# A change to a kernel

A Trainium2 kernel in raw Bass. Each change is traced through the code before it is run; then its result is given, and at the end why.

## The inputs

From the reference program:

~~~python
D_MODEL = 1024
BATCH = 1
SEQ = 512
DEPTH = 1
HEAD_DIM = 64
A_HEADS = 8
A_WIDTH = A_HEADS * HEAD_DIM
DECAY_LORA = 64
ICLR_LORA = 64
GATE_LORA = 160
GN_EPS = 64e-5
B_HEADS = 8
B_WIDTH = B_HEADS * HEAD_DIM
MOBA_BLOCK = 256
MOBA_TOP_K = 3
MOBA_Q_CHUNK = 16
FFN_HIDDEN = ((8 * D_MODEL // 3 + 255) // 256) * 256
RMS_EPS = 1e-6
SHIFT_WIDTH = 3 * A_WIDTH + DECAY_LORA + ICLR_LORA + GATE_LORA
PROJ_WIDTH = SHIFT_WIDTH + 3 * B_WIDTH + 2 * D_MODEL
kernel_name = "hybrid_rwkv7_moba_gated_block"
_drawn_inputs = setup_inputs
def setup_inputs(seed: int = 0) -> dict:
    key = jax.random.key(seed)
    ks = jax.random.split(key, 22)
    L = DEPTH
    f32 = jnp.float32
    def nrm(k, shape, scale):
        return jax.random.normal(k, shape, f32) * scale
    return {
        "x": nrm(ks[0], (BATCH, SEQ, D_MODEL), 1.0),
        "norm_mix_g": 1.0 + nrm(ks[1], (L, D_MODEL), 0.02),
        "w_in": nrm(ks[2], (L, D_MODEL, PROJ_WIDTH), D_MODEL ** -0.5),
        "mu_shift": jax.random.uniform(ks[3], (L, SHIFT_WIDTH), f32),
        "w0": jax.random.uniform(ks[4], (L, A_WIDTH), f32, -6.0, 0.0),
        "w_decay_up": nrm(ks[5], (L, DECAY_LORA, A_WIDTH), 0.5 * DECAY_LORA ** -0.5),
        "a0": nrm(ks[6], (L, A_WIDTH), 0.5),
        "w_iclr_up": nrm(ks[7], (L, ICLR_LORA, A_WIDTH), ICLR_LORA ** -0.5),
        "w_gate_up": nrm(ks[8], (L, GATE_LORA, A_WIDTH), GATE_LORA ** -0.5),
        "k_k": 0.85 + nrm(ks[9], (L, A_WIDTH), 0.05),
        "k_a": 1.0 + nrm(ks[10], (L, A_WIDTH), 0.05),
        "r_k": nrm(ks[11], (L, A_HEADS, HEAD_DIM), 0.1),
        "ln_x_w": 1.0 + nrm(ks[12], (L, A_WIDTH), 0.02),
        "ln_x_b": nrm(ks[13], (L, A_WIDTH), 0.02),
        "w_up_a": nrm(ks[14], (L, A_WIDTH, D_MODEL), A_WIDTH ** -0.5),
        "w_up_b": nrm(ks[15], (L, B_WIDTH, D_MODEL), B_WIDTH ** -0.5),
        "w_o": nrm(ks[16], (L, D_MODEL, D_MODEL), D_MODEL ** -0.5),
        "norm_ffn_g": 1.0 + nrm(ks[17], (L, D_MODEL), 0.02),
        "w_ffn_in": nrm(ks[18], (L, D_MODEL, 2 * FFN_HIDDEN), D_MODEL ** -0.5),
        "w_ffn_out": nrm(ks[19], (L, FFN_HIDDEN, D_MODEL), FFN_HIDDEN ** -0.5),
        "norm_final_g": 1.0 + nrm(ks[20], (D_MODEL,), 0.02),
    }
def setup_inputs(seed=0):
    import zlib
    import numpy as np
    out = dict(_drawn_inputs(seed))
    spreads = {}
    factors = {'norm_mix_g': 3.801,
     'w_decay_up': 7.212,
     'k_k': 27.079,
     'k_a': 3.041,
     'ln_x_w': 61.998,
     'ln_x_b': 59.278,
     'norm_ffn_g': 11.659,
     'norm_final_g': 8.763}
    for name, (base, spread) in spreads.items():
        noise = np.random.default_rng([zlib.crc32(name.encode()), seed]).standard_normal(out[name].shape)
        drawn = base * np.exp(spread * noise) if base else spread * noise
        out[name] = __import__('jax').numpy.asarray(drawn.astype(out[name].dtype))
    for name, factor in factors.items():
        out[name] = (out[name] * factor).astype(out[name].dtype)
    return out
~~~

## The kernel

This version passes the check below. Parts that the changes do not touch are left out, as marked.

~~~python
from contextlib import ExitStack
import concourse.bass as bass
from concourse import mybir
F32 = mybir.dt.float32
F32R = mybir.dt.float32r
U32 = mybir.dt.uint32
ALU = mybir.AluOpType
ACT = mybir.ActivationFunctionType
AX = mybir.AxisListType
P = 128
D = 1024
T = 512
KD = D // P
TT = T // P
# ... lines 15 to 19 left out
GH = GL // 2
F = 2816
FT = F // P
# ... lines 23 to 35 left out
U_RKV = 3
U_VB = 15
U_QK = 19
U_GATE = 27
# ... lines 40 to 47 stand in the diff
LAST_DOWN = 4
RKV_TILE = [4, 5, 6, 7, 0, 1, 2, 3, 8, 9, 10, 11]
VB_BANK = [7, 0, 5, 6]
FILL_BANK = [7, 3]
ROW = 4 * T
NRAW = 2
NSPL = 4
LEAD = 3
PC = {}
# ... lines 57 to 62 left out
def build(nc, x, norm_mix_g, w_in, mu_shift, w0, w_decay_up, a0, w_iclr_up, w_gate_up, k_k, k_a, r_k,
# ... lines 64 to 67 left out
    w_ffn_in, w_ffn_out = w_ffn_in[0], w_ffn_out[0]
    with ExitStack() as ctx:
        at = [(nc.sbuf_base + 31) // 32 * 32]
        def sb(name, shape, dt=F32):
            t = nc.alloc_sbuf_tensor_at(name, shape, dt, offset=at[0])
            n = 4
            for s in shape[1:]:
                n *= s
            at[0] += (n + 31) // 32 * 32
            assert at[0] <= nc.sbuf_usable_end, (name, at[0])
            return t
        def sem(name):
            return ctx.enter_context(nc.semaphore(name))
        PS = ctx.enter_context(nc.psum_tensor("PS", [P, 8, 512], F32))
# ... lines 82 to 89 left out
        ss = sb("ss", [P, 3, TT])
# ... lines 91 to 93 left out
        at[0] = (at[0] + ROW - 1) // ROW * ROW
        hT_hi = sb("hT_hi", [P, KD, T], F32R)
        hT_lo = sb("hT_lo", [P, KD, T], F32R)
        wraw = sb("wraw", [P, NRAW, 1024])
        w_hi = sb("w_hi", [P, NSPL, 1024], F32R)
        w_lo = sb("w_lo", [P, NSPL, 1024], F32R)
        base = at[0]
# ... lines 101 to 104 left out
        at[0] = base
        lmix = sb("lmix", [P, 3, 512])
        assert at[0] <= mixers
        at[0] = base
        stage = sb("stage", [P, 2, NP_, T])
        at[0] = mixers
# ... lines 111 to 115 left out
        at[0] = mixers
# ... lines 117 to 119 left out
        at[0] = mixers
# ... lines 121 to 126 left out
        at[0] = gate_at
# ... lines 128 to 134 left out
        at[0] = lora_at
# ... lines 136 to 151 left out
        at[0] = base
        sq = sb("sq", [P, NP_, T])
        kk = sb("kk", [P, NP_, T])
        at[0] = scratch
        sg = sb("sg", [P, NP_, T])
        X = sb("X", [P, NP_, T])
        at[0] = scratch
        Mfull = sb("Mfull", [P, NP_, 2, TT, P])
        inverse_at = at[0]
        at[0] = scratch
# ... lines 162 to 168 left out
        at[0] = inverse_at
# ... lines 170 to 172 left out
        at[0] = inverse_at
# ... lines 174 to 183 left out
        at[0] = top
        V_b = sb("V_b", [P, TT, AW])
        at[0] = top
        aT = sb("aT", [P, NP_, T])
        at[0] = mixers
# ... lines 189 to 195 left out
        assert at[0] <= gate_at
        at[0] = B_tok_at
        alibi = sb("alibi", [P, 2, T])
        assert at[0] <= kkE_at
        at[0] = kkE_at
        sc = sb("sc", [P, 2, 2, T])
        Pr = sb("Pr", [P, 2, 2, T])
        assert at[0] == Bt_at
        qkT = sb("qkT", [P, 2 * NP_, T])
        at[0] = mixed
        mixT_hi = sb("mixT_hi", [P, KD, T], F32R)
        mixT_lo = sb("mixT_lo", [P, KD, T], F32R)
        gmul = sb("gmul", [P, 2, 2, T])
# ... lines 209 to 221 stand in the diff
        at[0] = base
        xn2 = sb("xn2", [P, TT, D])
        junk2 = sb("junk2", [P, D])
        gffn = sb("gffn", [P, D])
        at[0] = base
# ... lines 227 to 232 left out
        w_lo_ready = sem("w_lo_ready")
        w_used = sem("w_used")
# ... lines 235 to 251 left out
        hlo_ready = sem("hlo_ready")
# ... lines 253 to 348 left out
        x_again = sem("x_again")
        x2_ready = sem("x2_ready")
        sgf_ready = sem("sgf_ready")
        gact_ready = sem("gact_ready")
# ... lines 353 to 358 stand in the diff
        fin_last = sem("fin_last")
        gx_ready = sem("gx_ready")
        half_ms = sem("half_ms")
        out_done = sem("out_done")
# ... lines 363 to 365 left out
        def wide(col, n=P):
            return col.unsqueeze(2).to_broadcast([P, col.shape[1], n])
        def unit_width(u):
            return KD * GH if isinstance(u, int) and u in (U_LORA + 1, U_LORA + 2) else 1024
# ... lines 370 to 377 left out
        def load_param(queue, row, loaded):
            src, name, wdt = row
            o, k = PC[name]
            queue.dma_start(prow[o:o + k, 0:wdt], src.rearrange("(r c) -> r c", c=wdt)).then_inc(loaded, 16)
        block = ctx.enter_context(nc.Block())
        @block.sync
        def _(sp):
            def start_unit(u, fourth):
                slot = fourth % NRAW
                if not isinstance(u, int) or u >= NRAW:
                    sp.wait_ge(w_lo_ready, u - NRAW + 1)
                return slot
            def load_cols(u, fourth, w, c0, n=P, k0=0):
                slot = start_unit(u, fourth)
                dst = wraw[:, slot, 0:8 * n].rearrange("p (k c) -> p k c", k=8)
                src = w.rearrange("(k p) c -> p k c", p=P)
                for h in range(2):
                    sp.dma_start(dst[:, 4 * h:4 * h + 4, :], src[:, 4 * h:4 * h + 4, bass.ds(c0, n)])\
                      .then_inc(w_loaded[slot], 16)
            def load_rows(u, fourth, w, r0):
                slot = start_unit(u, fourth)
                for h in range(2):
                    sp.dma_start(wraw[:, slot, 512 * h:512 * h + 512],
                                 w[bass.ds(r0, P), 512 * h:512 * h + 512]).then_inc(w_loaded[slot], 16)
# ... lines 402 to 480 left out
            with sp.Fori(0, KD // 4) as i:
                for m in range(4):
                    slot = start_unit(U_UP + 4 * i + m, U_UP + m)
                    dst = wraw[:, slot, :].rearrange("p (k c) -> p k c", k=8)
                    for h, w in enumerate((w_up_a, w_up_b)):
                        sp.dma_start(dst[:, 4 * h:4 * h + 4, :],
                                     w.rearrange("(k p) c -> p k c", p=P)[:, :, bass.ds((4 * i + m) * P, P)])\
                          .then_inc(w_loaded[slot], 16)
            for k in range(KD):
                load_rows(U_WO + k, U_WO + k, w_o, P * k)
                if k == 4:
                    sp.wait_ge(gmul_ready, KD + 2)
# ... lines 493 to 510 stand in the diff
                sp.dma_start(outd[:, t, :], fin[:, t, :]).then_inc(out_done, 16)
            t = WO_ORDER[-1]
            sp.wait_ge(fin_ready, TT)
            sp.dma_start(outd[:, t, 0:D // 2], fin[:, t, 0:D // 2]).then_inc(out_done, 16)
            sp.wait_ge(out_done, 16 * (TT + 1))
        @block.gpsimd
        def _(pool):
# ... lines 518 to 533 left out
            pool.memset(ss[:, 2, :], 0.0).then_inc(consts, 1)
# ... lines 535 to 537 left out
            for i in range(2):
                link(pool.affine_select(out=m_si[:, i, :], in_=m_si[:, i, :], compare_op=ALU.is_ge, fill=0.0,
                                        base=i - 1, pattern=[[1, P]], channel_multiplier=-1))
# ... lines 541 to 546 left out
            def exponents(p):
                pool.wait_ge(X_ready, p + 1)
                link(pool.tensor_tensor(by_chunk(X[:, p, :]), by_chunk(X[:, p, :]), wide(x63[:, p, :]), ALU.subtract))
                pool.tensor_tensor(sg[:, p, :], X[:, p, :], sg[:, p, :], ALU.subtract).then_inc(P_ready, 1)
# ... lines 551 to 641 left out
                pool.tensor_scalar(alibi[:, h % 2, :], alibi[:, h % 2, :], 0.25, None, ALU.mult)\
                    .then_inc(alibi_ready, 1)
            with pool.Fori(0, KD // 2) as i:
                for j in range(2):
# ... lines 646 to 651 stand in the diff
                s = fourth % NRAW
                act.wait_ge(w_loaded[s], (u - fourth % NRAW) // NRAW * 32 + 32 if isinstance(u, int)
                            else (u - s) * (32 // NRAW) + 32)
                if not isinstance(u, int) or u >= NSPL:
                    act.wait_ge(w_used, u - NSPL + 1)
                n = unit_width(u)
                act.activation(w_hi[:, fourth % NSPL, 0:n], wraw[:, s, 0:n], ACT.Copy).then_inc(w_hi_ready, 1)
            def squares(src, junk_, which, t, ready, tile=None):
# ... lines 660 to 663 left out
                act.activation(junk_[:], src[:, tile, :], ACT.Square, accum_out=ss[:, which, t:t + 1])\
# ... lines 665 to 687 left out
            def keep_part(u):
                np_ = GH if 0 < u < U_RKV else P
                act.wait_ge(w_used, u + 1)
                if u == 0:
                    act.wait_ge(omu_ready, 1)
                if u < U_RKV:
                    dst, i = lmix[0:np_, u, :], 12 + u
                else:
                    dst, i = rkvT[:, RKV_TILE[u - U_RKV], :], RKV_TILE[u - U_RKV]
                act.activation(dst, PS[0:np_, shift_bank(u), :], ACT.Copy, scale=omu[0:np_, i:i + 1])\
                   .then_inc(tm_ready, 1)
            def lora_inputs():
                act.wait_ge(mixed_ready, U_LORA + 3)
                act.activation(loraT[0:HD, :], lmix[0:HD, 0, :], ACT.Tanh)
                act.activation(loraT[HD:P, :], lmix[HD:P, 0, :], ACT.Copy).then_inc(lora_ready, 1)
                act.activation(gdT[:], lmix[0:GH, 1:3, :], ACT.Sigmoid).then_inc(lora_ready, 1)
# ... lines 704 to 732 left out
            def row_scale(p):
                act.wait_ge(R_ready, p + 1)
                act.activation(rkvT[:, p, :], rkvT[:, p, :], ACT.Copy, scale=pc("r_k", p, 1)).then_inc(r_scaled, 1)
# ... lines 736 to 739 left out
            def tokens(c):
                for i, (dst, bank) in enumerate(((V_tok, 2), (B_tok, 3), (K_tok, 0))[0:3 if c < TT - 1 else 1]):
# ... lines 742 to 745 left out
                    act.activation(dst[:], PS[:, bank, :], ACT.Copy).then_inc(tok_ready, 1)
            def join_32(c, half):
# ... lines 748 to 752 left out
                act.activation(TmT[lo, :, hi], PS[lo, 6 + half, 256:512].rearrange("p (h c) -> p h c", c=QB),
                               ACT.Copy).then_inc(T_ready, 1)
# ... lines 755 to 768 left out
            def gate_out(p):
                if p == 0:
                    act.wait_ge(gate_mm, 1)
                act.activation(gT[:, p, :], PS[:, 1 + p, :], ACT.Copy).then_inc(gate_ready, 1)
# ... lines 773 to 783 left out
            def ya_hi(c):
# ... lines 785 to 788 left out
                act.activation(yaT_hi[:, :, c * P:(c + 1) * P], yT[:], ACT.Copy).then_inc(yahi_ready, 1)
# ... lines 790 to 820 left out
            act.wait_ge(w_used, U_VB + 4)
            act.wait_ge(kp_ready, NP_)
            for t in range(TT):
                act.activation(V_b[:, t, :], PS[:, VB_BANK[t], :], ACT.Copy).then_inc(vb_ready, 1)
            def fill_out(n):
                act.wait_ge(w_used, U_QK + n + 1)
# ... lines 827 to 867 left out
            def ob_hi(p):
                act.wait_ge(pv_mm, TT * (p + 1))
                act.activation(obT_hi[:, p, :], PS[:, 1, :], ACT.Copy).then_inc(obhi_ready, 1)
# ... lines 871 to 885 left out
            def mix_hi(k):
                act.wait_ge(msum_ready, k + 1)
                act.activation(mixT_hi[:, k, :], msum[:, k % 2, :], ACT.Copy).then_inc(mixhi_ready, 1)
            for k in range(KD):
                if k == 1:
                    act.wait_ge(oblo_ready, NP_)
                act.activation(gates[:, KD - 1 - k], gates[:, KD - 1 - k], ACT.Sigmoid).then_inc(sgate_ready, 1)
# ... lines 893 to 902 left out
            def tile_hi(t):
                act.wait_ge(xT_ready, KD + t + 1)
                act.activation(hT_hi[:, :, t * P:(t + 1) * P].rearrange("p (a b) c -> p a b c", a=2),
                               PS[:, 2 * t:2 * t + 2, :].rearrange("p a (b c) -> p a b c", c=P), ACT.Copy)\
# ... lines 907 to 910 left out
            tile_norm(2)
            tile_hi(1)
            split_hi(U_FI + 1, U_FI + 1)
            tile_hi(2)
# ... lines 915 to 936 stand in the diff
                std(2 * TT + n)
            t = WO_ORDER[-1]
            for h in range(2):
                hc = slice(h * D // 2, (h + 1) * D // 2)
# ... lines 941 to 946 left out
            act.activation(fin[:, t, D // 2:D], xg3[:], ACT.Copy, scale=rstd[:, 2, TT - 1:TT]).then_inc(fin_last, 1)
# ... lines 948 to 950 left out
        def _(dve):
# ... lines 952 to 956 left out
            def split_lo(u, fourth):
                s, q = fourth % NRAW, fourth % NSPL
                dve.wait_ge(w_hi_ready, u + 1)
                n = unit_width(u)
                dve.tensor_tensor(w_lo[:, q, 0:n], wraw[:, s, 0:n], w_hi[:, q, 0:n].bitcast(F32), ALU.subtract)\
                   .then_inc(w_lo_ready, 1)
            def mean_square(which, t):
# ... lines 964 to 966 left out
                dve.tensor_scalar(s, s, 1.0 / D, RMS_EPS, ALU.mult, ALU.add).then_inc(ms_ready, 1)
            def norm(src, dst, which, t, tile=None):
# ... lines 969 to 974 left out
                if dst is not None:
                    dve.tensor_scalar(dst[:, tile, :], src[:, tile, :], r, None, ALU.mult).then_inc(xn_ready, 1)
            def h_lo(which, name):
                for k in range(KD):
                    dve.wait_ge(hhi_ready, which * KD + k + 1)
                    dve.scalar_tensor_tensor(out=hT_lo[:, k, :], in0=PS[:, k, :], scalar=pc(name, k, 1),
                                             in1=hT_hi[:, k, :].bitcast(F32), op0=ALU.mult, op1=ALU.subtract)\
                       .then_inc(hlo_ready, 1)
# ... lines 983 to 990 left out
            dve.tensor_scalar(omka[:], pc("k_a"), -1.0, 1.0, ALU.mult, ALU.add).then_inc(omka_ready, 1)
# ... lines 992 to 998 left out
            def shift(u):
                np_ = P
                if u == U_LORA:
                    dst, mu = lmix[:, 0, :], pc("mu_wa")
                elif u < U_RKV:
                    np_ = GH
                    dst, mu = lmix[0:GH, u, :], par[0:GH, PC["mu_g"][0] + u - 1:PC["mu_g"][0] + u]
                else:
                    tile = RKV_TILE[u - U_RKV]
                    dst, mu = rkvT[:, tile, :], pc("mu", tile, 1)
                dve.wait_ge(tm_ready, u + 1)
                dve.scalar_tensor_tensor(out=dst[:, 1:T], in0=PS[0:np_, shift_bank(u), 0:T - 1], scalar=mu,
                                         in1=dst[:, 1:T], op0=ALU.mult, op1=ALU.add).then_inc(mixed_ready, 1)
# ... lines 1012 to 1052 left out
            def scores(c):
                if c == 0:
                    dve.wait_ge(score_zeros, 1)
                for q in range(8):
# ... lines 1057 to 1060 left out
                    dst = (MT_rb if q < 4 else LK_rk)[:, h:h + 2]
                    mask = m_si[:].unsqueeze(1).to_broadcast([P, 2, 2, P])
                    src = cols(q % 4, "p (h k t) -> p h k t", h=2, k=2)
                    dve.copy_predicated(out=dst, mask=mask.bitcast(U32), data=src).then_inc(score_ready, 1)
# ... lines 1065 to 1083 left out
            def state(c):
                src = PS[:, 0, 0:256].rearrange("p (a d) -> p a d", d=HD)
# ... lines 1086 to 1091 left out
                else:
                    dve.tensor_tensor(S_sb[:], src, wide(gg[:, :, c], HD), ALU.mult).then_inc(S_ready, 1)
            def y_centre(c):
# ... lines 1095 to 1100 left out
                dve.scalar_tensor_tensor(out=yc[:].rearrange("p (a b) d -> p a b d", a=2),
                                         in0=wide(ysum[:], HD).rearrange("p (a b) d -> p a b d", a=2),
                                         scalar=-1.0 / HD, in1=y.rearrange("p a (b d) -> p a b d", d=HD),
                                         op0=ALU.mult, op1=ALU.add).then_inc(yc_ready, 1)
            def y_var(c):
                dve.wait_ge(ysq_ready, c + 1)
                link(dve.tensor_reduce(yvar[:], ysq, AX.X, ALU.add))
                dve.tensor_scalar(yvar[:], yvar[:], 1.0 / HD, GN_EPS, ALU.mult, ALU.add).then_inc(yvar_ready, 1)
# ... lines 1109 to 1173 left out
            dve.memset(ss[:, 0, 0:1], 0.0).then_inc(gmul_ready, 2)
# ... lines 1175 to 1196 left out
            def gate_copy(m):
                dve.wait_ge(w_used, U_GATE + m + 1)
# ... lines 1199 to 1217 left out
            def mix_lo(k):
                dve.wait_ge(mixhi_ready, k + 1)
                dve.tensor_tensor(mixT_lo[:, k, :], msum[:, k % 2, :], mixT_hi[:, k, :].bitcast(F32), ALU.subtract)\
                   .then_inc(mixlo_ready, 1)
            for k in range(KD):
                split_lo(U_UP + k + LEAD, U_UP + k + LEAD)
                dve.wait_ge(sgate_ready, k + 1)
                dve.wait_ge(w_used, U_UP + k + 1)
                dve.tensor_tensor(gmul[:, k % 2], gates[:, KD - 1 - k], PS[:, 2 * (k % 2):2 * (k % 2) + 2, :], ALU.mult)\
                   .then_inc(gmul_ready, 1)
                if k:
                    mix_lo(k - 1)
            mix_lo(KD - 1)
# ... lines 1231 to 1236 stand in the diff
                    dve.wait_ge(wo_mm, t + 1)
                else:
                    dve.wait_ge(w_used, U_WO + KD)
                dve.tensor_tensor(x2[:, t, :].rearrange("p (a b) -> p a b", a=2),
                                  x2[:, t, :].rearrange("p (a b) -> p a b", a=2), PS[:, 2 * t:2 * t + 2, :],
                                  ALU.add).then_inc(x2_ready, 1)
# ... lines 1243 to 1247 left out
            def tile_lo(t):
                dve.wait_ge(hhi_ready, KD + t + 1)
                dve.tensor_tensor(hT_lo[:, :, t * P:(t + 1) * P].rearrange("p (a b) c -> p a b c", a=2),
                                  PS[:, 2 * t:2 * t + 2, :].rearrange("p a (b c) -> p a b c", c=P),
                                  hT_hi[:, :, t * P:(t + 1) * P].bitcast(F32).rearrange("p (a b) c -> p a b c", a=2),
                                  ALU.subtract).then_inc(hlo_ready, 1)
# ... lines 1254 to 1260 left out
            tile_lo(1)
            tile_add(3)
            split_lo(U_FI + 1, U_FI + 1)
            tile_norm(3)
# ... lines 1265 to 1292 stand in the diff
                if n == 0:
                    dve.wait_ge(gfin_loaded, 16)
                dve.scalar_tensor_tensor(out=fin[:, t, :], in0=x3[:, t, :], scalar=rstd[:, 2, n:n + 1],
                                         in1=gfin[:], op0=ALU.mult, op1=ALU.mult).then_inc(fin_ready, 1)
            for n, t in enumerate(WO_ORDER[:-1]):
                dve.wait_ge(z_mm_out, n + 1)
                dve.tensor_tensor(x3[:, t, :].rearrange("p (a b) -> p a b", a=2),
                                  x2[:, t, :].rearrange("p (a b) -> p a b", a=2), PS[:, 2 * t:2 * t + 2, :],
                                  ALU.add).then_inc(x3_ready, 1)
                finish(n, t)
            t = WO_ORDER[-1]
            half = [slice(h * D // 2, (h + 1) * D // 2) for h in range(2)]
# ... lines 1305 to 1312 left out
            dve.tensor_scalar(s, last_ss[:, 0:1], 1.0 / D, RMS_EPS, ALU.mult, ALU.add).then_inc(half_ms, 1)
# ... lines 1314 to 1323 left out
        def _(pe):
            def three(out_, a_hi, a_lo, b_hi, b_lo, start, stop):
                pe.matmul(out_, a_hi, b_hi, start=start, stop=False)
                pe.matmul(out_, a_hi, b_lo, start=False, stop=False)
                return pe.matmul(out_, a_lo, b_hi, start=False, stop=stop)
            def project(u, fourth, bank, width=P, act_=(hT_hi, hT_lo), k0=0, nk=KD, fresh=None):
                q = fourth % NSPL
                for k in range(nk):
                    if fresh is not None:
                        pe.wait_ge(hlo_ready, fresh + k + 1)
                    w = slice((k0 + k) * width, (k0 + k + 1) * width)
                    ins = three(PS[0:width, bank, :], w_hi[:, q, w], w_lo[:, q, w], act_[0][:, k, :],
                                act_[1][:, k, :], k == 0, k == nk - 1)
                return ins
            def take(u):
                pe.wait_ge(w_lo_ready, u + 1)
# ... lines 1340 to 1415 left out
            def tokens(c):
                cs = slice(c * P, (c + 1) * P)
                for i, (bank, sd) in enumerate(((2, 7), (3, 8), (0, 5))[0:3 if c < TT - 1 else 1]):
                    pe.wait_ge(score_ready, 8 * c + sd)
                    for p in range(NP_):
                        src = (rkvT[:, 8 + p, cs], Bt[:, p, cs], Kt[:, p, cs])[i]
# ... lines 1422 to 1560 left out
            for u in range(N_SHIFT):
# ... lines 1562 to 1564 left out
                project(u, u, shift_bank(u), GH if u in (U_LORA + 1, U_LORA + 2) else P, fresh=0 if u == 0 else None)\
                    .then_inc(w_used, 1)
# ... lines 1567 to 1586 left out
            for j in range(4):
# ... lines 1588 to 1595 left out
                for kk_ in range(2):
                    k = 2 * j + kk_
                    w = slice(512 * kk_, 512 * kk_ + 512)
                    for t in range(TT):
                        ts = slice(t * P, (t + 1) * P)
                        ins = three(PS[:, VB_BANK[t], :], hT_hi[:, k, ts], hT_lo[:, k, ts], w_hi[:, q, w], w_lo[:, q, w],
                                    k == 0, k == KD - 1)
                ins.then_inc(w_used, 1)
# ... lines 1604 to 1669 left out
            def gate(n, half):
# ... lines 1671 to 1682 left out
                if half:
                    ins.then_inc(w_used, 1)
# ... lines 1685 to 1702 left out
            with pe.Fori(0, KD // 4) as i:
                for m in range(4):
# ... lines 1705 to 1710 left out
                    project(u, U_UP + m, b + 1, act_=(obT_hi, obT_lo), k0=4, nk=4).then_inc(w_used, 1)
            def by_rows(k, t):
                q = (U_WO + k) % NSPL
                ts = slice(t * P, (t + 1) * P)
# ... lines 1715 to 1719 left out
            for k in range(KD - LAST):
# ... lines 1721 to 1726 left out
                ins.then_inc(w_used, 1)
# ... lines 1728 to 1733 left out
            for t in range(TT):
                for k in range(KD - LAST, KD):
# ... lines 1736 to 1738 left out
                    if t == TT - 1:
                        ins.then_inc(w_used, 1)
# ... lines 1741 to 1744 left out
            def half_unit(n, cols_):
                u = U_FI + n
                q = u % NSPL
                for k in range(KD):
                    w = slice(k * P, (k + 1) * P)
                    ins = three(PS[:, n, cols_], w_hi[:, q, w], w_lo[:, q, w], hT_hi[:, k, cols_], hT_lo[:, k, cols_],
                                k == 0 and cols_.start == 0, k == KD - 1 and cols_.start > 0)
                return ins
            first, second = slice(0, T // 2), slice(T // 2, T)
            pe.wait_ge(hlo_ready, KD + 2)
            for n in range(3):
                if n == 2:
                    tile_T(TT - 1)
                take(U_FI + n)
                half_unit(n, first)
            pe.wait_ge(hlo_ready, KD + 4)
            for n in range(3):
# ... lines 1762 to 1797 stand in the diff
                for k in range(FT - LAST_DOWN, FT):
                    ins = down_half(k, WO_ORDER[-1], h, False, k == FT - 1)
                ins.then_inc(z_mm_out, 1)
_INS = ["x", "norm_mix_g", "w_in", "mu_shift", "w0", "w_decay_up", "a0", "w_iclr_up", "w_gate_up", "k_k", "k_a",
        "r_k", "ln_x_w", "ln_x_b", "w_up_a", "w_up_b", "w_o", "norm_ffn_g", "w_ffn_in", "w_ffn_out", "norm_final_g"]
# ... lines 1803 to 1817 left out
~~~

## The check

Each version is built for the chip and then run in the instruction-level simulator with its race detector on. The run must end, and the outputs must be finite and agree with the reference within bounds. A version can fail by a data race, a semaphore race, a deadlock, NaN or inf, wrong values, a read of memory that it has not written, or a refusal by the build. The simulator fills memory that was never written with NaN and refuses most reads of bytes that still belong to an earlier tile.

## Change 1, to the kernel above

~~~diff
--- before.py
+++ after.py
@@ -40,8 +40,12 @@
 U_UP = 43
 U_WO = 51
 U_FI = 59
-U_FO = 103
+CLASSIC = 4
+PAIRS = FT - CLASSIC
+U_FO = U_FI + 2 * CLASSIC
 N_UNITS = U_FO + FT
+TH = T // 2
+KH = KD // 2
 N_SHIFT = 15
 WO_ORDER = [2, 3, 0, 1]
 LAST = 3
@@ -209,13 +213,32 @@
         msum = sb("msum", [P, 2, T])
         mix_end = at[0]
         at[0] = base
-        act_hi = sb("act_hi", [P, FT, T], F32R)
-        act_lo = sb("act_lo", [P, FT, T], F32R)
+        hid = sb("hid", [P, FT, T])
+        ring_at = at[0]
+        hS = sb("hS", [P, 4, 2, KH, TH], F32R)
+        wraw2 = sb("wraw2", [P, 2, 1024])
+        at[0] = ring_at
+        hid_hi = sb("hid_hi", [P, NSPL, T], F32R)
+        hid_lo = sb("hid_lo", [P, NSPL, T], F32R)
+        assert at[0] <= ring_at + 4 * KH * TH * 4
+        at[0] = base + 12 * T * 4
+        hsum = sb("hsum", [P, 5, KH, TH])
+        assert at[0] <= ring_at
+        at[0] = base + 2 * FT * T * 4
         x2 = sb("x2", [P, TT, D])
         gfin = sb("gfin", [P, D])
+        wsum = sb("wsum", [P, 4, 512])
         sgf = sb("sgf", [P, 2, T])
         gact = sb("gact", [P, 2, T])
-        prod = sb("prod", [P, 2, T])
+        up = sb("up", [P, T])
+        p1s = sb("p1s", [P, TH])
+        p5s = sb("p5s", [P, TH])
+        u2s = sb("u2s", [P, TH])
+        vs = sb("vs", [P, TH])
+        c21 = sb("c21", [P, TH])
+        c11 = sb("c11", [P, TH])
+        u4s = sb("u4s", [P, TH])
+        wpair = [wraw, wraw2]
         at[0] = mix_end
         gates = sb("gates", [P, KD, 2, T])
         assert at[0] <= top
@@ -353,6 +376,17 @@
         prod_ready = sem("prod_ready")
         acthi_ready = sem("acthi_ready")
         actlo_ready = sem("actlo_ready")
+        pair_loaded = [sem(f"pair_loaded{i}") for i in range(2)]
+        hsum_ready = sem("hsum_ready")
+        hS_hi_ready = sem("hS_hi_ready")
+        hS_lo_ready = sem("hS_lo_ready")
+        wsum_ready = sem("wsum_ready")
+        comb_hi_ready = sem("comb_hi_ready")
+        comb_lo_ready = sem("comb_lo_ready")
+        prod7_mm = sem("prod7_mm")
+        kept_ready = sem("kept_ready")
+        out_sum = sem("out_sum")
+        side_sum = sem("side_sum")
         x3_ready = sem("x3_ready")
         gfin_loaded = sem("gfin_loaded")
         fin_ready = sem("fin_ready")
@@ -493,18 +527,32 @@
                     for t in range(TT):
                         sp.dma_start(x2[:, t, :], xd[:, t, :]).then_inc(x_again, 16)
                     sp.dma_start(gffn[:], norm_ffn_g[0].partition_broadcast(P)).then_inc(x_again, 16)
-            with sp.Fori(0, FT // 2) as i:
-                for j in range(2):
-                    u = U_FI + 4 * i + 2 * j
-                    f = U_FI + 2 * j
-                    load_cols(u, f, w_ffn_in, (2 * i + j) * P)
-                    load_cols(u + 1, f + 1, w_ffn_in, F + (2 * i + j) * P)
-            load_rows(U_FO, U_FO, w_ffn_out, 0)
+            for k in range(CLASSIC):
+                u = U_FI + 2 * k
+                load_cols(u, u, w_ffn_in, k * P)
+                load_cols(u + 1, u + 1, w_ffn_in, F + k * P)
+            def load_two(i, odd):
+                src = w_ffn_in.rearrange("(k p) c -> p k c", p=P)
+                for g in range(2):
+                    dst = wpair[odd][:, g, :].rearrange("p (k c) -> p k c", k=8)
+                    for h in range(2):
+                        sp.dma_start(dst[:, 4 * h:4 * h + 4, :],
+                                     src[:, 4 * h:4 * h + 4, bass.ds(g * F + (CLASSIC + i) * P, P)])\
+                          .then_inc(pair_loaded[odd], 16)
+            load_two(1, 1)
+            sp.wait_ge(w_lo_ready, U_FO)
+            load_two(0, 0)
+            with sp.Fori(1, PAIRS // 2) as i:
+                for odd in range(2):
+                    sp.wait_ge(comb_lo_ready, 4 * (2 * i + odd) - 4)
+                    load_two(2 * i + odd, odd)
+            sp.wait_ge(comb_lo_ready, 4 * (PAIRS - 1))
+            load_rows(U_FO, U_FO + 2, w_ffn_out, 0)
             with sp.Fori(0, (FT - 2) // 4) as i:
                 for j in range(4):
-                    load_rows(U_FO + 1 + 4 * i + j, U_FO + 1 + j, w_ffn_out, (4 * i + 1 + j) * P)
-            load_rows(U_FO + FT - 1, U_FO + FT - 1, w_ffn_out, (FT - 1) * P)
-            sp.wait_ge(actlo_ready, FT)
+                    load_rows(U_FO + 1 + 4 * i + j, U_FO + 3 + j, w_ffn_out, (4 * i + 1 + j) * P)
+            load_rows(U_FO + FT - 1, U_FO + FT + 1, w_ffn_out, (FT - 1) * P)
+            sp.wait_ge(prod_ready, FT + 2)
             sp.dma_start(gfin[:], norm_final_g.partition_broadcast(P)).then_inc(gfin_loaded, 16)
             for n, t in enumerate(WO_ORDER[:-1]):
                 sp.wait_ge(fin_ready, n + 1)
@@ -646,6 +694,52 @@
                     pool.wait_ge(gmul_ready, 2 * i + j + 3)
                     pool.tensor_tensor(msum[:, j, :], gmul[:, j, 0, :], gmul[:, j, 1, :], ALU.add)\
                         .then_inc(msum_ready, 1)
+            first, second = slice(0, TH), slice(TH, T)
+            def h_raw(dst, kh, cols_):
+                ks = slice(KH * kh, KH * kh + KH)
+                pool.tensor_tensor(hsum[:, dst], hT_hi[:, ks, cols_].bitcast(F32), hT_lo[:, ks, cols_].bitcast(F32),
+                                   ALU.add).then_inc(hsum_ready, 1)
+            def h_comb(n, dst, a, b, op):
+                pool.wait_ge(hsum_ready, n)
+                pool.tensor_tensor(hsum[:, dst], hsum[:, a], hsum[:, b], op).then_inc(hsum_ready, 1)
+            pool.wait_ge(hlo_ready, KD + TT)
+            h_raw(0, 0, second)
+            h_raw(1, 1, second)
+            h_comb(2, 1, 0, 1, ALU.add)
+            h_raw(2, 0, first)
+            h_comb(4, 4, 1, 2, ALU.subtract)
+            h_comb(5, 0, 2, 0, ALU.subtract)
+            h_raw(3, 1, first)
+            h_comb(7, 3, 3, 4, ALU.subtract)
+            def weight_sums(i, odd, turn):
+                g, u = wpair[odd][:, 0, :], wpair[odd][:, 1, :]
+                b21, b11, b12, b22 = g[:, 512:1024], g[:, 0:512], u[:, 0:512], u[:, 512:1024]
+                pool.wait_ge(pair_loaded[odd], 64 * turn + 64)
+                if not isinstance(i, int) or i:
+                    pool.wait_ge(comb_lo_ready, 4 * i - 3)
+                pool.tensor_tensor(wsum[:, 0], b12, b11, ALU.subtract).then_inc(wsum_ready, 1)
+                pool.wait_ge(wsum_ready, 4 * i + 1)
+                pool.tensor_tensor(wsum[:, 1], b22, wsum[:, 0], ALU.subtract).then_inc(wsum_ready, 1)
+                if not isinstance(i, int) or i:
+                    pool.wait_ge(comb_lo_ready, 4 * i - 1)
+                pool.tensor_tensor(wsum[:, 2], b22, b12, ALU.subtract).then_inc(wsum_ready, 1)
+                pool.wait_ge(wsum_ready, 4 * i + 2)
+                pool.tensor_tensor(wsum[:, 3], wsum[:, 1], b21, ALU.subtract).then_inc(wsum_ready, 1)
+            def side_sums(i):
+                pool.wait_ge(kept_ready, 2 * i + 2)
+                pool.wait_ge(out_sum, 7 * i + 1)
+                pool.tensor_tensor(u4s[:], u2s[:], p5s[:], ALU.add).then_inc(side_sum, 1)
+                pool.wait_ge(out_sum, 7 * i + 3)
+                pool.tensor_tensor(up[:, TH:T], vs[:], p5s[:], ALU.add).then_inc(side_sum, 1)
+            weight_sums(0, 0, 0)
+            with pool.Fori(0, PAIRS // 2 - 1) as i:
+                weight_sums(2 * i + 1, 1, i)
+                side_sums(2 * i)
+                weight_sums(2 * i + 2, 0, i + 1)
+                side_sums(2 * i + 1)
+            weight_sums(PAIRS - 1, 1, PAIRS // 2 - 1)
+            side_sums(PAIRS - 2)
+            side_sums(PAIRS - 1)
         @block.scalar
         def _(act):
             def split_hi(u, fourth):
@@ -915,22 +1009,74 @@
             tile_norm(3)
             split_hi(U_FI + 2, U_FI + 2)
             tile_hi(3)
-            with act.Fori(0, FT // 2) as i:
-                for j in range(2):
-                    u = U_FI + 4 * i + 2 * j
-                    f = U_FI + 2 * j
-                    split_hi(u + LEAD, f + LEAD)
-                    act.wait_ge(w_used, u + 1)
-                    act.activation(sgf[:, j, :], PS[:, 2 * j, :], ACT.Sigmoid).then_inc(sgf_ready, 1)
-                    split_hi(u + 1 + LEAD, f + 1 + LEAD)
-                    act.wait_ge(prod_ready, 2 * i + j + 3)
-                    act.activation(act_hi[:, bass.ds(2 * i + j, 1), :], prod[:, j:j + 1, :], ACT.Copy)\
-                       .then_inc(acthi_ready, 1)
-            with act.Fori(0, (FT - LEAD) // 4) as i:
+            def comb_hi(q, src, n=1024):
+                act.activation(w_hi[:, q, 0:n], src, ACT.Copy).then_inc(comb_hi_ready, 1)
+            def sums_hi(q):
+                comb_hi(q, wsum[:, 2 * (q - 1):2 * q].rearrange("p a b -> p (a b)"))
+            for k in range(CLASSIC):
+                u = U_FI + 2 * k
+                if u + LEAD < U_FO:
+                    split_hi(u + LEAD, u + LEAD)
+                act.wait_ge(w_used, u + 1)
+                if k > 1:
+                    act.wait_ge(prod_ready, k + 1)
+                act.activation(sgf[:, k % 2, :], PS[:, 2 * k, :], ACT.Sigmoid).then_inc(sgf_ready, 1)
+                if u + 1 + LEAD < U_FO:
+                    split_hi(u + 1 + LEAD, u + 1 + LEAD)
+                if k == 2:
+                    for n, (c, src) in enumerate(((3, 1), (5, 4), (6, 0), (8, 3))):
+                        act.wait_ge(hsum_ready, c)
+                        act.activation(hS[:, n, 0], hsum[:, src], ACT.Copy).then_inc(hS_hi_ready, 1)
+                if k == 3:
+                    act.wait_ge(wsum_ready, 2)
+                    act.wait_ge(w_used, U_FO - 1)
+                    sums_hi(1)
+                    comb_hi(0, wpair[0][:, 0, :])
+            act.wait_ge(w_used, U_FO)
+            def down_hi(k, r):
+                act.wait_ge(prod_ready, k + 3)
+                if not isinstance(k, int) or k >= NSPL:
+                    act.wait_ge(w_used, U_FO + k - NSPL + 1)
+                act.activation(hid_hi[:, r:r + 1, :], hid[:, bass.ds(k, 1), :], ACT.Copy).then_inc(acthi_ready, 1)
+                split_hi(U_FO + k, U_FO + 2 + r)
+            def pair_act(i, odd, turn, last=False):
+                act.wait_ge(wsum_ready, 4 * i + 4)
+                act.wait_ge(prod7_mm, 7 * i + 6)
+                sums_hi(2)
+                act.wait_ge(prod7_mm, 7 * i + 7)
+                comb_hi(3, wpair[odd][:, 1, 512:1024], 512)
+                act.wait_ge(prod7_mm, 7 * i + 8)
+                act.activation(p1s[:], PS[:, 4 * odd, 0:TH], ACT.Copy).then_inc(kept_ready, 1)
+                act.wait_ge(prod7_mm, 7 * i + 9)
+                act.wait_ge(prod_ready, CLASSIC + i + 2)
+                act.activation(p5s[:], PS[:, 4 * odd + 1, 0:TH], ACT.Copy).then_inc(kept_ready, 1)
+                act.wait_ge(prod7_mm, 7 * i + 10)
+                if last:
+                    down_hi(0, 0)
+                else:
+                    act.wait_ge(wsum_ready, 4 * i + 6)
+                    sums_hi(1)
+                act.wait_ge(out_sum, 7 * i + 2)
+                act.activation(sgf[:, odd, 0:TH], c11[:], ACT.Sigmoid).then_inc(sgf_ready, 1)
+                if not last:
+                    act.wait_ge(prod7_mm, 7 * i + 11)
+                    act.wait_ge(pair_loaded[1 - odd], 64 * (turn + odd) + 64)
+                    comb_hi(0, wpair[1 - odd][:, 0, :])
+                act.wait_ge(out_sum, 7 * i + 5)
+                act.activation(sgf[:, odd, TH:T], c21[:], ACT.Sigmoid).then_inc(sgf_ready, 1)
+            with act.Fori(0, PAIRS // 2 - 1) as i:
+                for odd in range(2):
+                    pair_act(2 * i + odd, odd, i)
+            for odd in range(2):
+                pair_act(PAIRS - 2 + odd, odd, PAIRS // 2 - 1, last=odd == 1)
+            for k in range(1, 4):
+                act.wait_ge(prod7_mm, 7 * PAIRS + (6 if k == 1 else 7))
+                down_hi(k, k)
+            with act.Fori(1, FT // 4) as i:
                 for j in range(4):
-                    split_hi(U_FO + LEAD + 4 * i + j, U_FO + LEAD + j)
-            for u in range(U_FO + LEAD + (FT - LEAD) // 4 * 4, N_UNITS):
-                split_hi(u, u)
+                    down_hi(4 * i + j, j)
+            for k in range(FT // 4 * 4, FT):
+                down_hi(k, k % 4)
             act.activation(warm[:, 3:4], warm[:, 0:1], ACT.Sqrt)
             for n, t in enumerate(WO_ORDER[:-1]):
                 squares(x3, junk3, 2, n, (x3_ready, n + 1), t)
@@ -1231,6 +1377,7 @@
             for k in range(KD - 2):
                 split_lo(U_WO + k + LEAD, U_WO + k + LEAD)
             dve.memset(ss[:, 0, 0:1], 0.0).then_inc(prod_ready, 2)
+            dve.memset(ss[:, 0, 1:2], 0.0).then_inc(prod7_mm, 7)
             dve.wait_ge(x_again, 16 * (TT + 1))
             def tile_add(t):
                 if t < TT - 1:
@@ -1265,28 +1412,83 @@
             tile_lo(2)
             split_lo(U_FI + 2, U_FI + 2)
             tile_lo(3)
-            with dve.Fori(0, FT // 2) as i:
-                for j in range(2):
-                    u = U_FI + 4 * i + 2 * j
-                    f = U_FI + 2 * j
-                    k = 2 * i + j
-                    split_lo(u + LEAD, f + LEAD)
-                    dve.wait_ge(sgf_ready, k + 1)
-                    dve.tensor_tensor(gact[:, j, :], sgf[:, j, :], PS[:, 2 * j, :], ALU.mult).then_inc(gact_ready, 1)
-                    split_lo(u + 1 + LEAD, f + 1 + LEAD)
-                    dve.wait_ge(gact_ready, k + 1)
-                    dve.wait_ge(w_used, u + 2)
-                    dve.tensor_tensor(prod[:, j, :], gact[:, j, :], PS[:, 2 * j + 1, :], ALU.mult)\
-                       .then_inc(prod_ready, 1)
-                    dve.wait_ge(acthi_ready, k + 1)
-                    dve.tensor_tensor(act_lo[:, bass.ds(k, 1), :], prod[:, j:j + 1, :],
-                                      act_hi[:, bass.ds(k, 1), :].bitcast(F32), ALU.subtract)\
-                       .then_inc(actlo_ready, 1)
-            with dve.Fori(0, (FT - LEAD) // 4) as i:
+            def comb_lo(c, q, src, n=1024):
+                dve.wait_ge(comb_hi_ready, c)
+                dve.tensor_tensor(w_lo[:, q, 0:n], src, w_hi[:, q, 0:n].bitcast(F32), ALU.subtract)\
+                   .then_inc(comb_lo_ready, 1)
+            def sums_lo(c, q):
+                comb_lo(c, q, wsum[:, 2 * (q - 1):2 * q].rearrange("p a b -> p (a b)"))
+            for k in range(CLASSIC):
+                u = U_FI + 2 * k
+                j = k % 2
+                if u + LEAD < U_FO:
+                    split_lo(u + LEAD, u + LEAD)
+                dve.wait_ge(sgf_ready, k + 1)
+                dve.tensor_tensor(gact[:, j, :], sgf[:, j, :], PS[:, 2 * k, :], ALU.mult).then_inc(gact_ready, 1)
+                if u + 1 + LEAD < U_FO:
+                    split_lo(u + 1 + LEAD, u + 1 + LEAD)
+                if k == 2:
+                    for n, src in enumerate((1, 4, 0, 3)):
+                        dve.wait_ge(hS_hi_ready, n + 1)
+                        dve.tensor_tensor(hS[:, n, 1], hsum[:, src], hS[:, n, 0].bitcast(F32), ALU.subtract)\
+                           .then_inc(hS_lo_ready, 1)
+                if k == 3:
+                    sums_lo(1, 1)
+                    comb_lo(2, 0, wpair[0][:, 0, :])
+                dve.wait_ge(gact_ready, k + 1)
+                dve.wait_ge(w_used, u + 2)
+                dve.tensor_tensor(hid[:, k, :], gact[:, j, :], PS[:, 2 * k + 1, :], ALU.mult).then_inc(prod_ready, 1)
+            def down_lo(k, r):
+                dve.wait_ge(acthi_ready, k + 1)
+                dve.tensor_tensor(hid_lo[:, r:r + 1, :], hid[:, bass.ds(k, 1), :], hid_hi[:, r:r + 1, :].bitcast(F32),
+                                  ALU.subtract).then_inc(actlo_ready, 1)
+                split_lo(U_FO + k, U_FO + 2 + r)
+            def pair_dve(i, odd, last=False):
+                p17, p53, p64, p2 = [PS[:, 4 * odd + n, 0:TH] for n in range(4)]
+                sums_lo(4 * i + 3, 2)
+                comb_lo(4 * i + 4, 3, wpair[odd][:, 1, 512:1024], 512)
+                dve.wait_ge(kept_ready, 2 * i + 1)
+                dve.wait_ge(prod7_mm, 7 * i + 10)
+                dve.tensor_tensor(u2s[:], p1s[:], p64, ALU.add).then_inc(out_sum, 1)
+                if last:
+                    down_lo(0, 0)
+                else:
+                    sums_lo(4 * i + 5, 1)
+                dve.wait_ge(prod7_mm, 7 * i + 11)
+                dve.tensor_tensor(c11[:], p1s[:], p2, ALU.add).then_inc(out_sum, 1)
+                dve.wait_ge(out_sum, 7 * i + 1)
+                dve.wait_ge(prod7_mm, 7 * i + 12)
+                dve.tensor_tensor(vs[:], u2s[:], p17, ALU.add).then_inc(out_sum, 1)
+                dve.wait_ge(sgf_ready, CLASSIC + 2 * i + 1)
+                dve.wait_ge(out_sum, 7 * i + 2)
+                dve.tensor_tensor(gact[:, odd, 0:TH], sgf[:, odd, 0:TH], c11[:], ALU.mult).then_inc(out_sum, 1)
+                if not last:
+                    comb_lo(4 * i + 6, 0, wpair[1 - odd][:, 0, :])
+                dve.wait_ge(out_sum, 7 * i + 3)
+                dve.wait_ge(prod7_mm, 7 * i + 13)
+                dve.tensor_tensor(c21[:], vs[:], p64, ALU.subtract).then_inc(out_sum, 1)
+                dve.wait_ge(side_sum, 2 * i + 1)
+                dve.wait_ge(prod7_mm, 7 * i + 14)
+                dve.tensor_tensor(up[:, 0:TH], u4s[:], p53, ALU.add).then_inc(out_sum, 1)
+                dve.wait_ge(sgf_ready, CLASSIC + 2 * i + 2)
+                dve.wait_ge(out_sum, 7 * i + 5)
+                dve.tensor_tensor(gact[:, odd, TH:T], sgf[:, odd, TH:T], c21[:], ALU.mult).then_inc(out_sum, 1)
+                dve.wait_ge(out_sum, 7 * i + 7)
+                dve.wait_ge(side_sum, 2 * i + 2)
+                dve.tensor_tensor(hid[:, bass.ds(CLASSIC + i, 1), :], gact[:, odd:odd + 1, :], up[:].unsqueeze(1),
+                                  ALU.mult).then_inc(prod_ready, 1)
+            with dve.Fori(0, PAIRS // 2 - 1) as i:
+                for odd in range(2):
+                    pair_dve(2 * i + odd, odd)
+            for odd in range(2):
+                pair_dve(PAIRS - 2 + odd, odd, last=odd == 1)
+            for k in range(1, 4):
+                down_lo(k, k)
+            with dve.Fori(1, FT // 4) as i:
                 for j in range(4):
-                    split_lo(U_FO + LEAD + 4 * i + j, U_FO + LEAD + j)
-            for u in range(U_FO + LEAD + (FT - LEAD) // 4 * 4, N_UNITS):
-                split_lo(u, u)
+                    down_lo(4 * i + j, j)
+            for k in range(FT // 4 * 4, FT):
+                down_lo(k, k % 4)
             def finish(n, t):
                 mean_square(2, n)
                 norm(None, None, 2, n)
@@ -1762,36 +1964,65 @@
                 half_unit(n, second).then_inc(w_used, 1)
             take(U_FI + 3)
             project(U_FI + 3, U_FI + 3, 3).then_inc(w_used, 1)
-            with pe.Fori(1, FT // 2) as i:
-                for j in range(2):
-                    k = 2 * i + j
-                    for g in range(2):
-                        u = U_FI + 4 * i + 2 * j + g
-                        f = U_FI + 2 * j + g
-                        take(u)
-                        if g == 0:
-                            pe.wait_ge(prod_ready, k + 1)
-                        project(u, f, 2 * j + g).then_inc(w_used, 1)
+            for k in range(2, CLASSIC):
+                for g in range(2):
+                    u = U_FI + 2 * k + g
+                    take(u)
+                    project(u, u, 2 * k + g).then_inc(w_used, 1)
+            def product(out_, q, half, moving):
+                for k in range(KH):
+                    w = slice(512 * half + k * P, 512 * half + (k + 1) * P)
+                    ins = three(out_, w_hi[:, q, w], w_lo[:, q, w], moving[0][:, k, :], moving[1][:, k, :],
+                                k == 0, k == KH - 1)
+                ins.then_inc(prod7_mm, 1)
+            h_first, h_second = slice(0, TH), slice(TH, T)
+            a11 = hT_hi[:, 0:KH, h_first], hT_lo[:, 0:KH, h_first]
+            a12 = hT_hi[:, KH:KD, h_first], hT_lo[:, KH:KD, h_first]
+            a22 = hT_hi[:, KH:KD, h_second], hT_lo[:, KH:KD, h_second]
+            s1, s2, s3, s4 = [(hS[:, n, 0], hS[:, n, 1]) for n in range(4)]
+            def pair_pe(i, odd):
+                p17, p53, p64, p2 = [PS[:, 4 * odd + n, 0:TH] for n in range(4)]
+                pe.wait_ge(prod_ready, CLASSIC + i + 1)
+                pe.wait_ge(comb_lo_ready, 4 * i + 2)
+                product(p17, 0, 0, a11)
+                product(p53, 1, 0, s1)
+                product(p64, 1, 1, s2)
+                product(p2, 0, 1, a12)
+                pe.wait_ge(comb_lo_ready, 4 * i + 3)
+                pe.wait_ge(kept_ready, 2 * i + 1)
+                product(p17, 2, 0, s3)
+                pe.wait_ge(out_sum, 7 * i + 1)
+                product(p64, 2, 1, a22)
+                pe.wait_ge(comb_lo_ready, 4 * i + 4)
+                pe.wait_ge(kept_ready, 2 * i + 2)
+                product(p53, 3, 0, s4)
+            pe.wait_ge(hS_lo_ready, 4)
+            with pe.Fori(0, PAIRS // 2) as i:
+                for odd in range(2):
+                    pair_pe(2 * i + odd, odd)
             def down_half(k, t, h, start, stop):
-                q = (U_FO + k) % NSPL
+                q = (U_FO + 2 + k) % NSPL
                 ts = slice(t * P, (t + 1) * P)
                 w = slice(512 * h, 512 * h + 512)
-                return three(PS[:, 2 * t + h, :], act_hi[:, k, ts], act_lo[:, k, ts], w_hi[:, q, w], w_lo[:, q, w],
-                             start, stop)
+                return three(PS[:, 2 * t + h, :], hid_hi[:, k % NSPL, ts], hid_lo[:, k % NSPL, ts], w_hi[:, q, w],
+                             w_lo[:, q, w], start, stop)
             def down(k, t, start, stop):
                 down_half(k, t, 0, start, stop)
                 return down_half(k, t, 1, start, stop)
             for k in range(FT - LAST_DOWN):
                 take(U_FO + k)
-                pe.wait_ge(actlo_ready, 1 if k == 0 else FT)
-                for t in WO_ORDER:
+                pe.wait_ge(actlo_ready, k + 1)
+                for t in WO_ORDER if k else range(TT):
                     if k == 0 and t == 0:
-                        pe.wait_ge(prod_ready, FT + 2)
+                        pe.wait_ge(prod_ready, FT + 1)
+                    if k == 0 and t == 2:
+                        pe.wait_ge(out_sum, 7 * PAIRS - 1)
                     ins = down(k, t, k == 0, False)
                 ins.then_inc(w_used, 1)
             for t in WO_ORDER[:-1]:
                 for k in range(FT - LAST_DOWN, FT):
                     take(U_FO + k)
+                    pe.wait_ge(actlo_ready, k + 1)
                     ins = down(k, t, False, k == FT - 1)
                 ins.then_inc(z_mm_out, 1)
             for h in range(2):
~~~

### Trace

1. Hunks in order.
- Constants: U_FO becomes 59+8=67, PAIRS=18, TH=256, KH=4.
- SBUF: `hid`, `hS`, `wraw2`, `hid_hi/lo`, `hsum`, `wsum`, `up` and seven half tiles appear; `act_hi/lo` and `prod` go.
- Eleven semaphores are added.
- SP: four classic pairs, then `load_two` for 18 pairs, then output weights with ring index U_FO+2+k.
- Pool: sums of hT and of weights, plus `side_sums`.
- ACT: splits of sums, kept products, `down_hi`.
- DVE: `prod7_mm` gets 7; combinations, then `down_lo`.
- PE: seven products per pair in banks 4*odd..4*odd+3, then the down projection from a four-slot ring.

2. Algebra. With g=(b11,b21) and u=(b12,b22), wsum holds T1=b12-b11, T2=b22-T1, T3=b22-b12, T4=T2-b21. The hsum sequence gives [1]=A21+A22=S1, [4]=S1-A11=S2, [0]=A11-A21=S3, [3]=A12-S2=S4. ACT copies sources 1,4,0,3 at counts 3,5,6,8, the counts at which each is made. Products are A11·b11, S1·T1, S2·T2, A12·b21, S3·T3, A22·T4, S4·b22. Outputs: c11=P1+P2, c21=P1+P6+P7-P4, first up=P1+P6+P5+P3, second up=P1+P6+P7+P5. This is Winograd's form with every sign right.

3. Placement, relative to base. hid is 22*2048=45056 bytes. hS is 32768, ending at 77824; wraw2 ends at 86016, below x2 at 90112. hsum is 24576..45056, while xn2, junk2 and gffn end exactly at 24576. hid[12] first overwrites hsum at pair 8, long after DVE's last hS read. hid_hi and hid_lo take 16384 bytes, exactly hS[0] and hS[1]. Those are last read by products 2 and 3 of pair 17; `down_hi(0, 0)` follows the wait `7 * i + 10`, which counts both. The ring is safe.

4. Does everything fit? x2 16384, gfin 4096, wsum 8192, sgf and gact 8192, up 2048 and seven 1024-byte tiles bring the end to base+136192, against base+122880 before. hT, wraw and the splits take 73728 bytes, so these two make 209920 before the constants. The Trainium skill's SBUF page gives about 208 KiB usable, which is near, but the constants are in lines left out and the value of `sbuf_usable_end` is not printed. The sum cannot be formed; it remains a risk.

5. Loads. `load_two(1, 1)` follows unit 66's load, which waited w_lo_ready 65. DVE splits unit 64 only after the w_o tiles are added, so older tenants of wraw2 are finished. `load_two(0, 0)` waits 67, when both wraw slots are split. Pair j then waits comb_lo 4j-4, the fourth split of pair j-2; that split descends from wsum_ready 4(j-2)+4, so the Pool reads are covered too. Each load adds 64, and the same buffer's next load starts only after consumption, so counts cannot mix. Unit 67 overwrites wraw slot 1 after comb_lo 68, pair 16's last split: 4*16+4. Unit 68 waits w_lo 67, as the formula needs.

6. Weight slots. Comb order is 1 (slot 1), 2 (slot 0), then 4i+3 (slot 2), 4i+4 (slot 3), 4i+5 (slot 1), 4i+6 (slot 0) on both ACT and DVE. In pair 0, `prod7_mm` starts at 7 and the products raise it to 8..14. For pair i, slot 2's previous use ends at 7i+6, slot 3's at 7i+7, slot 1's at 7i+10, slot 0's at 7i+11; each is the number ACT waits for. Before pair 0, slots 1 and 0 hold units 65 and 64, covered by w_used 66; slots 2 and 3 by w_used 67.

7. Could the DVE increment of 7 and PE's increments compete? PE's first product waits prod_ready 5, whose third hid write comes after the DVE memset. They are ordered.

8. wsum reuse. Pool writes entries 0 and 1 after comb_lo 4i-3, and entries 2 and 3 after 4i-1, the previous pair's splits. Its own reads wait wsum_ready 4i+1 and 4i+2. Each core reads its own partitions.

9. PSUM. Pair 0 waits prod_ready 5, so hid 0..2 are done and banks 0..3 free. Pair 1 waits 6, freeing banks 6 and 7. Pair 2 waits 7, so pair 0 is done. Within a pair, P7 overwrites bank 0 after kept 2i+1, P4 bank 2 after out_sum 7i+1, P3 bank 1 after kept 2i+2. DVE's readers wait 10, 11, 12, 13, 14. No two engines share a bank unordered. Each product starts its own bank group, so the zero-region rule is kept.

10. Scratch. p1s is rewritten after ACT passed out_sum 7i+5, beyond c11's 7i+2. Could p5s be rewritten while Pool still needs it? Pair i+1 waits prod_ready CLASSIC+i+3, meaning hid of pair i is written; that write waited side_sum 2i+2. The same chain protects u4s and the second half of `up`, since Pool waits for the new p5s. u2s and vs are likewise behind the side_sum waits. DVE reads of its own results wait 7i+1, 2, 3, 5 and 7.

11. Circular waits? Pool runs weight_sums(i+1) before side_sums(i). It needs comb_lo 4i+3, produced at the start of DVE's pair i without side sums. The next load needs only comb_lo of pair i-1. ACT's wait for wsum 4i+6 is met by Pool's first two sums. At classic k=3, ACT needs pair 0 loaded, hence split_lo(66), which DVE did at k=2. No cycle appears.

12. Down projection. Unit 67+k with fourth 69+k: parity and the w_loaded count agree, and q=(69+k)%4. Slots 1, 2, 3, 0 for k=0..3 are released at 7i+10 of pair 17, 7*18+6, 7*18+7 and earlier. For k≥4, w_used U_FO+k-3 means unit k-4 is consumed; k=21 needs 85, exactly the first 18 units. prod_ready for k=21 is 24=22+2. For k=0, PE enters banks 0..3 after prod_ready 23, meaning pair 16 is done, and banks 4..7 after out_sum 125=7*17+6, pair 17's last PSUM read.

13. Tail. x3, fin and junk3 are placed in lines left out. hid is entirely consumed before z_mm_out 1, but the ring at base+45056..61440 is still read for the later tiles. Previously the late rows were base+36864..45056 and 81920..90112. Three tiles of 16384, 16384 and 4096 bytes from base would end at 36864, but the placement of xg3 is not printed. That is a second unseen risk. gfin's new trigger writes only gfin's own bytes.

14. Legality: Pool touches only SBUF; matmul operands are F32R written by ACT or DVE; the register-indexed shapes are [P,1,T] on all sides. Winograd's extra rounding on fp32 sums is small.

15. The printed lines show no fault. The riskiest new access is hid_hi over hS[0] during the last pair, closed by `act.wait_ge(prod7_mm, 7 * i + 10)`. What remains is total space and the hidden tail aliases. The forecast is a pass.

Verdict before the run: it passes the check (chance of passing: 77 in 100).

### Result

The version passed the check. It also gave the right result on a Trainium2 chip.

## Why change 1 passed

A near version failed with a data race:

~~~text
PsumBankConflict: PSUM bank conflict (core 0): Activation READ(PS) and the earlier PE WRITE(PS) both use PSUM bank 0, partitions 0-31, and nothing orders them: the earlier instruction is PE instruction #2756 and engine Activation is only synchronized with PE instructions through #2749.
Prior Instruction I-6539 :  PE Matmult out=[dt.float32@PS_set+256:[[4096, 128], [1, 256]]] in=[dt.float32r@hS_131_set+512:[[8192, 128], [1, 256]], dt.float32r@w_hi_61_set+1280:[[4096, 128], [1, 128]]] start_tensor_calc=False stop_tensor_calc=False tile_size=(128, 128) tile_position=(0, 0) 
[cut]
~~~

From that version to this one (the hunks that bear on the fault; 9 others are left out):

~~~diff
--- before.py
+++ after.py
@@ -1034,8 +1047,8 @@
                 comb_hi(3, wpair[odd][:, 1, 512:1024], 512)
                 act.wait_ge(prod7_mm, 7 * i + 8)
-                act.activation(p1s[:], PS[:, 3 * odd, 0:TH], ACT.Copy).then_inc(kept_ready, 1)
+                act.activation(p1s[:], PS[:, 4 * odd, 0:TH], ACT.Copy).then_inc(kept_ready, 1)
                 act.wait_ge(prod7_mm, 7 * i + 9)
                 act.wait_ge(prod_ready, CLASSIC + i + 2)
-                act.activation(p5s[:], PS[:, 3 * odd, TH:T], ACT.Copy).then_inc(kept_ready, 1)
+                act.activation(p5s[:], PS[:, 4 * odd + 1, 0:TH], ACT.Copy).then_inc(kept_ready, 1)
                 act.wait_ge(prod7_mm, 7 * i + 10)
                 if last:
@@ -1431,31 +1445,35 @@
                 split_lo(U_FO + k, U_FO + 2 + r)
             def pair_dve(i, odd, last=False):
-                kept, gate, rest = PS[:, 3 * odd, :], PS[:, 3 * odd + 1, :], PS[:, 3 * odd + 2, :]
+                p17, p53, p64, p2 = [PS[:, 4 * odd + n, 0:TH] for n in range(4)]
                 sums_lo(4 * i + 3, 2)
                 comb_lo(4 * i + 4, 3, wpair[odd][:, 1, 512:1024], 512)
                 dve.wait_ge(kept_ready, 2 * i + 1)
                 dve.wait_ge(prod7_mm, 7 * i + 10)
-                dve.tensor_tensor(u2s[:], p1s[:], gate[:, 0:TH], ALU.add).then_inc(out_sum, 1)
+                dve.tensor_tensor(u2s[:], p1s[:], p64, ALU.add).then_inc(out_sum, 1)
                 if last:
                     down_lo(0, 0)
                 else:
                     sums_lo(4 * i + 5, 1)
-                dve.wait_ge(sgf_ready, CLASSIC + 2 * i + 1)
-                dve.tensor_tensor(gact[:, odd, 0:TH], sgf[:, odd, 0:TH], kept[:, 0:TH], ALU.mult).then_inc(out_sum, 1)
+                dve.wait_ge(prod7_mm, 7 * i + 11)
+                dve.tensor_tensor(c11[:], p1s[:], p2, ALU.add).then_inc(out_sum, 1)
                 dve.wait_ge(out_sum, 7 * i + 1)
                 dve.wait_ge(prod7_mm, 7 * i + 12)
-                dve.tensor_tensor(vs[:], u2s[:], gate[:, TH:T], ALU.add).then_inc(out_sum, 1)
+                dve.tensor_tensor(vs[:], u2s[:], p17, ALU.add).then_inc(out_sum, 1)
+                dve.wait_ge(sgf_ready, CLASSIC + 2 * i + 1)
+                dve.wait_ge(out_sum, 7 * i + 2)
+                dve.tensor_tensor(gact[:, odd, 0:TH], sgf[:, odd, 0:TH], c11[:], ALU.mult).then_inc(out_sum, 1)
                 if not last:
                     comb_lo(4 * i + 6, 0, wpair[1 - odd][:, 0, :])
                 dve.wait_ge(out_sum, 7 * i + 3)
                 dve.wait_ge(prod7_mm, 7 * i + 13)
-                dve.tensor_tensor(c21[:], vs[:], rest[:, 0:TH], ALU.subtract).then_inc(out_sum, 1)
-                dve.wait_ge(kept_ready, 2 * i + 2)
-                dve.tensor_tensor(up[:, TH:T], vs[:], p5s[:], ALU.add).then_inc(out_sum, 1)
+                dve.tensor_tensor(c21[:], vs[:], p64, ALU.subtract).then_inc(out_sum, 1)
+                dve.wait_ge(side_sum, 2 * i + 1)
                 dve.wait_ge(prod7_mm, 7 * i + 14)
-                dve.tensor_tensor(up[:, 0:TH], u2s[:], kept[:, TH:T], ALU.add).then_inc(out_sum, 1)
+                dve.tensor_tensor(up[:, 0:TH], u4s[:], p53, ALU.add).then_inc(out_sum, 1)
                 dve.wait_ge(sgf_ready, CLASSIC + 2 * i + 2)
+                dve.wait_ge(out_sum, 7 * i + 5)
                 dve.tensor_tensor(gact[:, odd, TH:T], sgf[:, odd, TH:T], c21[:], ALU.mult).then_inc(out_sum, 1)
                 dve.wait_ge(out_sum, 7 * i + 7)
+                dve.wait_ge(side_sum, 2 * i + 2)
                 dve.tensor_tensor(hid[:, bass.ds(CLASSIC + i, 1), :], gact[:, odd:odd + 1, :], up[:].unsqueeze(1),
                                   ALU.mult).then_inc(prod_ready, 1)
@@ -1966,19 +1982,19 @@
             s1, s2, s3, s4 = [(hS[:, n, 0], hS[:, n, 1]) for n in range(4)]
             def pair_pe(i, odd):
-                kept, gate, rest = PS[:, 3 * odd, :], PS[:, 3 * odd + 1, :], PS[:, 3 * odd + 2, :]
+                p17, p53, p64, p2 = [PS[:, 4 * odd + n, 0:TH] for n in range(4)]
                 pe.wait_ge(prod_ready, CLASSIC + i + 1)
                 pe.wait_ge(comb_lo_ready, 4 * i + 2)
-                product(kept[:, 0:TH], 0, 0, a11, True, False)
-                product(kept[:, TH:T], 1, 0, s1, False, False)
-                product(gate[:, 0:TH], 1, 1, s2, True, False)
+                product(p17, 0, 0, a11)
+                product(p53, 1, 0, s1)
+                product(p64, 1, 1, s2)
+                product(p2, 0, 1, a12)
+                pe.wait_ge(comb_lo_ready, 4 * i + 3)
                 pe.wait_ge(kept_ready, 2 * i + 1)
-                product(kept[:, 0:TH], 0, 1, a12, False, False)
-                pe.wait_ge(comb_lo_ready, 4 * i + 3)
-                product(gate[:, TH:T], 2, 0, s3, False, True)
-                pe.wait_ge(prod_ready, CLASSIC + i + 2)
-                product(rest[:, 0:TH], 2, 1, a22, True, True)
+                product(p17, 2, 0, s3)
+                pe.wait_ge(out_sum, 7 * i + 1)
+                product(p64, 2, 1, a22)
                 pe.wait_ge(comb_lo_ready, 4 * i + 4)
                 pe.wait_ge(kept_ready, 2 * i + 2)
-                product(kept[:, TH:T], 3, 0, s4, False, True)
+                product(p53, 3, 0, s4)
             pe.wait_ge(hS_lo_ready, 4)
             with pe.Fori(0, PAIRS // 2) as i:
~~~

The easiest place to break is ACT's copy of the first product while PE runs on. `act.wait_ge(prod7_mm, 7 * i + 8)` covers only product 1, and PE starts S1·T1 without waiting for the copy. What keeps it right is the bank split: `product(p17, 0, 0, a11)` writes bank `4 * odd`, `product(p53, 1, 0, s1)` writes bank `4 * odd + 1`, and p17 is written again only after `pe.wait_ge(kept_ready, 2 * i + 1)`.

The near version put S1·T1 in `kept[:, TH:T]`, the other half of bank `3 * odd`. Its message names a PE write at PS+256 from hS+512 and w_hi+1280: columns 256 on of bank 0, s1's hi part at k=2, slot 1 at k=2. That is `product(kept[:, TH:T], 1, 0, s1, False, False)`. With 12 matmuls a product, #2749 as the last of product 1 puts the first matmul of k=2 at #2756, as printed. The Activation read is likely `act.activation(p1s[:], PS[:, 3 * odd, 0:TH], ACT.Copy)`; its columns are disjoint from the write. The rule is in the message and on the Trainium skill's PSUM page: two engines need ordering per bank and quadrant, whatever the address.

The trace in hindsight. Step 9 decided it, by giving each product its bank and each rewrite its wait. It lists DVE's readers but not ACT's copies at `7 * i + 8` and `7 * i + 9`, so the overlap of P1's copy with S1·T1 is closed only by its general sentence. Step 1 is false in "Eleven semaphores are added": eleven lines are added, but `pair_loaded` holds two, which makes twelve. Step 4's space sum and step 13's tail aliases rested on left-out lines; the build settles the space, and the passing run found no fault in the aliases. The chip run gave the right result as well. The near version's fault is absent here.

To carry over. When a matmul schedule is repacked into PSUM banks, list for each ACT or DVE read the matmuls PE may issue after the count it waits for without first waiting for that read, and check that none writes that bank and quadrant, even in other columns.
